# A change to a kernel

A Trainium2 kernel in raw Bass. Each change is traced through the code before it is run; then its result is given, and at the end why.

## The inputs

From the reference program:

~~~python
D_MODEL = 1024
BATCH = 1
SEQ = 256
DEPTH = 2
CHUNK = 64
EPS = 1e-6
NEG_INF = -1e30
HEAD_DIM = 64
N_Q_HEADS = 8
N_KV_HEADS = 2
Q_WIDTH = N_Q_HEADS * HEAD_DIM
KV_WIDTH = N_KV_HEADS * HEAD_DIM
WINDOW = 128
WINDOW_CHUNKS = WINDOW // CHUNK
ROPE_THETA = 500000.0
ROT_DIM = HEAD_DIM // 4
LRU_WIDTH = D_MODEL // 2
LRU_BLOCKS = 8
LRU_BLOCK = LRU_WIDTH // LRU_BLOCKS
CONV_WIDTH = 4
LRU_C = 8.0
IN_SPLITS = (Q_WIDTH, Q_WIDTH + KV_WIDTH, Q_WIDTH + 2 * KV_WIDTH, Q_WIDTH + 2 * KV_WIDTH + LRU_WIDTH)
IN_WIDTH = Q_WIDTH + 2 * KV_WIDTH + 2 * LRU_WIDTH
MIX_WIDTH = Q_WIDTH + LRU_WIDTH
SSM_GROUP = 16
SSM_GROUPS = D_MODEL // SSM_GROUP
SSM_STATE = 64
DT_MIN = 0.001
DT_MAX = 0.1
N_GROUPS = 4
EXPERTS_PER_GROUP = 4
N_EXPERTS = N_GROUPS * EXPERTS_PER_GROUP
TOP_K = 2
D_FF_EXPERT = 512
N_AB = (DEPTH + 1) // 2
N_C = DEPTH // 2
kernel_name = "hybrid_swa_rglru_s5_hmoe_block"
~~~

The reference program's inputs, by name, type and shape:

~~~text
x: float32 [1, 256, 1024]
c: float32 [1, 1024]
positions: int32 [1, 256]
ada_w: float32 [2, 1024, 6144]
ada_b: float32 [2, 6144]
norm_mix_g: float32 [2, 1024]
norm_ffn_g: float32 [2, 1024]
ab_w_in: float32 [1, 1024, 1792]
ab_sinks: float32 [1, 8]
ab_conv_w: float32 [1, 4, 512]
ab_conv_b: float32 [1, 512]
ab_gate_a_w: float32 [1, 8, 64, 64]
ab_gate_a_b: float32 [1, 512]
ab_gate_x_w: float32 [1, 8, 64, 64]
ab_gate_x_b: float32 [1, 512]
ab_lambda: float32 [1, 512]
ab_w_out: float32 [1, 1024, 1024]
s5_a_re: float32 [1, 64, 64]
s5_a_im: float32 [1, 64, 64]
s5_log_dt: float32 [1, 64]
s5_b_re: float32 [1, 64, 64, 16]
s5_b_im: float32 [1, 64, 64, 16]
s5_c_re: float32 [1, 64, 16, 64]
s5_c_im: float32 [1, 64, 16, 64]
s5_d: float32 [1, 64, 16]
s5_glu_w: float32 [1, 1024, 2048]
s5_glu_b: float32 [1, 2048]
moe_wg: float32 [2, 1024, 4]
moe_bg: float32 [2, 4]
moe_we: float32 [2, 1024, 4, 4]
moe_be: float32 [2, 4, 4]
moe_w1: float32 [2, 16, 1024, 512]
moe_w3: float32 [2, 16, 1024, 512]
moe_w2: float32 [2, 16, 512, 1024]
final_g: float32 [1024]
~~~

## The kernel

This version passes the check below. Parts that the changes do not touch are left out, as marked.

~~~python
from contextlib import ExitStack
import concourse.bass as bass
from concourse import mybir
F32 = mybir.dt.float32
I32 = mybir.dt.int32
ALU = mybir.AluOpType
ACT = mybir.ActivationFunctionType
AX = mybir.AxisListType
P = 128
D = 1024
T = 256
NB = T // P
KD = D // P
HALF = 512
CHUNK = 64
HEAD = 64
NQ, NKV = 8, 2
# ... lines 18 to 20 left out
LT = LRU // P
CONV = 4
IN_W = NQ * HEAD + 2 * NKV * HEAD + 2 * LRU
NG, EPG = 4, 4
# ... lines 25 to 29 left out
STATE, CH = 64, 16
NQT = 32
# ... lines 32 to 36 left out
ASLOTS = 2
ASLOT = 2048
N_WIN, N_WOUT, N_GLU = 4, 2, 4
PER_GROUP = 3 * EPG
N_MOE = NG * PER_GROUP
ADA_BASE = N_WIN + N_WOUT + N_MOE
GLU_BASE = ADA_BASE + 2
MOE_BASE = (N_WIN + N_WOUT, GLU_BASE + N_GLU)
# ... lines 45 to 58 stand in the diff
                  ("conv_w", CONV * LT), ("conv_b", LT), ("ga_b", LT), ("gx_b", LT), ("lam", LT)):
    ROWS[_name] = (_at, _n)
    _at += _n
N_ROWS = _at
# ... lines 63 to 66 left out
    def link(self, ins):
        ins.then_inc(self.sem, 1)
        self.n += 1
        self.eng.wait_ge(self.sem, self.off + self.n)
# ... lines 71 to 75 left out
def build(nc, a, out):
    ctx = ExitStack()
    with ctx:
# ... lines 79 to 81 left out
        def S(name):
            if name not in sems:
                sems[name] = ctx.enter_context(nc.semaphore(name))
            return sems[name]
        ring = sb("ring", [P, SLOTS, SLOT])
        x = sb("x", [P, NB, D])
        xhat = sb("xhat", [P, NB, D])
# ... lines 89 to 91 left out
        ident = sb("ident", [P, P])
        ones = sb("ones", [P, P])
        before = sb("before", [P, P])
        slot_no = sb("slot_no", [P, P])
        cols = sb("cols", [P, N_ROWS])
        mod = sb("mod", [P, 2, 6, KD])
        modA = sb("modA", [P, 4, KD])
        adab = sb("adab", [P, 2, 6 * KD])
        stat = sb("stat", [P, 8])
        condc = sb("condc", [P, KD])
        wr_sb = sb("wr_sb", [P, 2, KD, NG + NG * EPG])
        rb = sb("rb", [P, 2, NG + NG * EPG])
        rt = sb("rt", [P, 320])
        rti = sb("rti", [P, 2 + NG], I32)
# ... lines 106 to 109 left out
        bank = [PS[:, i, :] for i in range(8)]
        def w3(off, *dims):
            n = 1
            for d in dims:
                n *= d
            v = work[:, off:off + n]
            if len(dims) == 1:
                return v
# ... lines 118 to 124 stand in the diff
        crow = yg[0:KD, 0, P:2 * P]
        brow = yg[0:6 * KD, 1, 0:2 * P].rearrange("r (l p) -> r l p", l=2)
# ... lines 127 to 137 left out
        sink = w3(o, NQ); o += NQ
        sp = w3(o, 4, LT); o += 4 * LT
# ... lines 140 to 147 left out
        lr_t = xhat[:, 0, :].rearrange("p (k t) -> p k t", t=T)
# ... lines 149 to 167 left out
        Bl = w3(o, 2, NQT, CH)
        s5i = w3(o + 2 * NQT * CH, 3, P)
# ... lines 170 to 195 left out
        def col(name, k):
            at, n = ROWS[name]
# ... lines 198 to 203 stand in the diff
                v -= 16
            eng.wait_ge(S(f"loaded{n % SLOTS}"), v if i is None else v + i * (16 * PER_GROUP // SLOTS))
        def u3(n, c=HALF):
            return ring[:, n % SLOTS, :].rearrange("p (k c) -> p k c", c=c)
        ada_v = a["ada_w"].rearrange("l (k p) n -> l p k n", p=P)
# ... lines 209 to 216 left out
        @block.sync
# ... lines 218 to 224 stand in the diff
                m = n - SLOTS
                if m < 0:
                    return
                if m in reader:
                    sp_.wait_ge(S(reader[m][0]), reader[m][1])
                else:
                    L = int(m >= MOE_BASE[1])
                    w, e = ORDER[(m - MOE_BASE[L]) % PER_GROUP]
                    sp_.wait_ge(S(signal[w]), 16 * L + EPG * ((m - MOE_BASE[L]) // PER_GROUP) + e + 1)
            def send(n, src, c, width):
                free_slot(n)
                sp_.dma_start(u3(n, c)[:, :, 0:width], src).then_inc(S(f"loaded{n % SLOTS}"), 16)
            def send_expert(L, j, group):
                w, e = ORDER[j]
# ... lines 239 to 261 stand in the diff
                for j in range(SLOTS):
# ... lines 263 to 276 left out
                with sp_.If(n_over > 0):
# ... lines 278 to 284 left out
                    sp_.wait_ge(S(f"over_used{L}"), SLOTS + 3 * EPG)
                if L == 0:
                    glu = a["s5_glu_w"][0].rearrange("(k p) n -> p k n", p=P)
                    for j in range(A_UNITS - A_MOE):
                        if j == 2:
                            for jj, q in enumerate((0, 2, 1, 3)):
                                send(GLU_BASE + jj, glu[:, :, q * HALF:(q + 1) * HALF], HALF, HALF)
# ... lines 292 to 298 stand in the diff
                sp_.wait_ge(S("out_ready"), b + 1)
                sp_.dma_start(out[0, b * P:(b + 1) * P, :], xhat[:, b, :]).then_inc(S("out_stored"), 16)
            sp_.wait_ge(S("out_stored"), 16 * NB)
        @block.gpsimd
# ... lines 303 to 321 stand in the diff
            g.iota(slot_no[:, :], pattern=[[1, P]], base=0, channel_multiplier=0,
                   allow_small_or_imprecise_dtypes=True).then_inc(S("consts_ready"), 1)
            ch.link(g.memset(slot_hi[:, 0:64], 0.0))
# ... lines 325 to 330 left out
            ch.link(g.memset(gaw[:, :, :, :], 0.0))
            for v, name in enumerate(("ab_gate_a_w", "ab_gate_x_w")):
                src = a[name][0].rearrange("(k b) d e -> b d k e", b=2)
# ... lines 334 to 342 stand in the diff
            g.memset(CT[:, :, :, :], 0.0).then_inc(S("tables_zero"), 1)
# ... lines 344 to 347 left out
            for table in (1, 0):
# ... lines 349 to 351 left out
                for n_ in (1, 2, 4, 8):
# ... lines 353 to 363 left out
                    ch.link(g.tensor_tensor(w32(4), w32(0), w32(1), ALU.mult))
                    ch.link(g.tensor_tensor(w32(0), w32(2), w32(3), ALU.subtract))
# ... lines 366 to 372 stand in the diff
            pool.wait_ge(S("x_new"), 2)
            with pool.Fori(0, KD) as k:
                for j in range(2):
                    if j == 0:
                        pool.wait_ge(S("q_ready"), 1 + 2 * k)
                    else:
                        pool.wait_ge(S("q_ready"), 2 + 2 * k)
# ... lines 380 to 398 left out
        def _(act):
# ... lines 400 to 402 left out
            ch = Chain(act, S("act_order"))
# ... lines 404 to 409 left out
            for name, (at, n) in ROWS.items():
                dst = rows[at:at + n, :]
                if name == "s5d":
                    src = a["s5_d"][0].rearrange("(k g) c -> k (g c)", k=KD)
                elif name == "conv_w":
                    src = a["ab_conv_w"][0].rearrange("j (k p) -> (j k) p", p=P)
                else:
                    src = names[name][0].rearrange("(k p) -> k p", p=P)
# ... lines 418 to 441 stand in the diff
                else:
                    act.wait_ge(S("x_new"), n)
                s.activation(xhat[:, 0, :], x[:, 0, :], ACT.Square, accum_out=stat[:, 0:1]).then_inc(S("ss_act"), 1)
                act.wait_ge(S("var_ready"), n + 1)
                s.activation(stat[:, 4:6], stat[:, 2:4], ACT.Sqrt).then_inc(S("std_ready"), 1)
            def modulate(n):
                L, sec = n // 2, (SH_M if n % 2 == 0 else SH_F)
                act.wait_ge(S("modA_ready"), n + 1)
                for k in (0, 1, 4, 5):
                    act.wait_ge(S("xT_ps"), 4 * n + k // 2 + 1)
                    s.activation(hT[:, k, :], bank[k // 2][:, (k % 2) * T:(k % 2 + 1) * T], ACT.Identity, scale=modA[:, n, k:k + 1],
                                 bias=mod[:, L, sec, k:k + 1]).then_inc(S("hT_act"), 1)
            def gate_row(n):
                act.wait_ge(S("grow_ps"), n + 1)
                if n:
                    act.wait_ge(S("x_new"), n)
# ... lines 458 to 471 stand in the diff
            for b in range(NB):
                act.wait_ge(S("q_ps"), b + 1)
                s.activation(qkv[:, b, 0:HALF], bank[4 + b], ACT.Copy).then_inc(S("q_evac"), 1)
            act.wait_ge(S("xr_ps"), 1)
            s.activation(xr[:, 0:2, :], bank[0].rearrange("p (j t) -> p j t", j=2), ACT.Copy)
            act.wait_ge(S("xr_ps"), 2)
            s.activation(xr[:, 2:4, :], bank[1].rearrange("p (j t) -> p j t", j=2), ACT.Copy).then_inc(S("xr_ready"), 1)
# ... lines 479 to 485 stand in the diff
                act.wait_ge(S("s_less_m"), b + 1)
# ... lines 487 to 494 left out
            for f in range(6):
# ... lines 496 to 498 left out
                s.activation(PT[:, f % 2, :], bank[6 if f % 2 == 0 else 0], ACT.Copy).then_inc(S("pT_ready"), 1)
            act.wait_ge(S("pv_done"), 2)
            s.activation(mixT[:, 0:4, 0:P], bank[1].rearrange("p (i t) -> p i t", i=4), ACT.Copy)
# ... lines 502 to 507 stand in the diff
                             bias=col("ga_b", j))
# ... lines 509 to 514 left out
            for j in range(LT):
                s.activation(lr_t[:, j, :], lr_r[:, j, :], ACT.Tanh, scale=sp[:, 2, j:j + 1])
            for j in range(LT):
# ... lines 518 to 524 stand in the diff
                for u in range(2):
                    s.dma_start(Cn[:, v, :, u * 64:(u + 1) * 64],
                                a[name][0].rearrange("(k g) c p -> (g c) k p", k=KD)).then_inc(S("cn_in"), 16)
            act.wait_ge(S("s5_in"), 16 * 5)
# ... lines 529 to 539 left out
            for w in range(2):
                for hf in range(2):
                    act.wait_ge(S("ct_ps"), 2 * w + hf + 1)
                    for u in range(2):
                        pr_ = slice(u * 64, u * 64 + 64)
                        dst = CT[pr_, w, hf * 4:hf * 4 + 4, :].rearrange("p k (q g c) -> p (k q) g c", g=2, c=CH)[:, :, u, :]
                        src = bank[6][pr_, :].rearrange("p (k g c) -> p k g c", g=2, c=CH)[:, :, u, :]
# ... lines 547 to 596 left out
            def cur(k, m):
# ... lines 598 to 600 left out
                s.activation(dcur[:, m:m + 1], cols[:, bass.ds(k + ROWS["s5d"][0], 1)], ACT.Copy).then_inc(
# ... lines 602 to 605 left out
            cur(1, 1)
# ... lines 607 to 615 stand in the diff
                    cur((2 * kk + m + 2) % KD, m)
                    s.activation(actT[:, bass.ds(2 * kk + m, 1), :], yv[:, :].unsqueeze(1),
                                 ACT.Gelu_apprx_tanh).then_inc(S("act_ready"), 1)
# ... lines 619 to 625 left out
            act.dma_start(fing, a["final_g"].rearrange("(o n) -> o n", o=1).to_broadcast([P, D])).then_inc(S("fg_in"), 16)
            norm(4)
# ... lines 628 to 666 stand in the diff
                link(v.scalar_tensor_tensor(hi, turns, -TWO_PI[0], src, ALU.mult, ALU.add))
                link(v.scalar_tensor_tensor(hi, turns, -TWO_PI[1], hi, ALU.mult, ALU.add))
# ... lines 669 to 676 stand in the diff
                link(v.tensor_tensor_reduce(out=xhat[:, 1, :], in0=x[:, 1, :], in1=x[:, 1, :], scale=1.0, scalar=0.0,
# ... lines 678 to 682 left out
                for b in range(NB):
                    last = v.tensor_scalar(xhat[:, b, :], x[:, b, :], stat[:, 6 + b:7 + b], None, ALU.mult)
                    if n < 4:
                        last.then_inc(S("xhat_ready"), 1)
# ... lines 687 to 699 stand in the diff
                at = ROWS[("mix0", "ffn0", "mix1", "ffn1")[n]][0]
                v.scalar_tensor_tensor(modA[:, n, :], mod[:, L, sec, :], 1.0, cols[:, at:at + KD],
# ... lines 702 to 720 left out
            v.tensor_scalar(rope[:, 2, :], rope[:, 2, :], -1.0, PI / 2, ALU.mult, ALU.add).then_inc(S("rope_arg"), 1)
# ... lines 722 to 734 stand in the diff
            dve.wait_ge(S("rope_ready"), 1)
            for b in range(NB):
# ... lines 737 to 747 left out
                kh = qkv[:, b, NQ * HEAD:640].rearrange("p (g n) -> p g n", g=NKV)
# ... lines 749 to 756 stand in the diff
            link(v.tensor_scalar(sk.rearrange("p (r i) -> p r i", r=2), sink[:, :].rearrange("p (i r) -> p r i", r=2),
# ... lines 758 to 799 left out
            for b in range(NB):
# ... lines 801 to 805 left out
                link(v.tensor_tensor(den, den, smx[:, 2, b * NQ:(b + 1) * NQ], ALU.add))
# ... lines 807 to 813 stand in the diff
            link(v.tensor_tensor(lr_i, lr_i, xc[:, :, :], ALU.mult))
# ... lines 815 to 821 stand in the diff
            link(last)
# ... lines 823 to 829 stand in the diff
                        gr = grow[:, h * HALF:(h + 1) * HALF]
                        link(v.tensor_tensor(tmp[:, h, :], psum(b, h), gr, ALU.mult))
# ... lines 832 to 860 left out
            v.tensor_tensor(R[q, 11, :], R[q, 16, :], R[q, 14, :], ALU.mult).then_inc(S("s5_rows"), 1)
# ... lines 862 to 875 left out
            def ffn(L):
# ... lines 877 to 901 left out
                sel = rt[:, 96:128].rearrange("p (b g e) -> p b g e", b=NB, g=NG)
# ... lines 903 to 967 left out
                with dve.Fori(0, NG) as i:
# ... lines 969 to 973 left out
                    for e in range(EPG):
                        dve.wait_ge(S("sil_ready"), 1 + 16 * L + 4 * i + e + 1)
# ... lines 976 to 978 left out
                        v.scalar_tensor_tensor(he[:, :], sil[:, :], gcur[:, e:e + 1], bank[2 + e % 2],
# ... lines 980 to 993 stand in the diff
                if L == 0:
                    dve.wait_ge(S("mod1_evac"), 1 + NG)
                    m1 = mod[:, 1].rearrange("p s k -> p (s k)")
                    v.tensor_tensor(m1[:, 0:4 * A_MOE], m1[:, 0:4 * A_MOE], adab[:, 1, 0:4 * A_MOE],
                                    ALU.add).then_inc(S("mod_cols"), 1)
                    dve.wait_ge(S("mod_cols"), 3)
# ... lines 1000 to 1004 left out
                tmp = w3(W0 + NB * (NG + 1) * P, 2, HALF)
# ... lines 1006 to 1065 left out
                    v.tensor_tensor(f2(pr[:, 3, :]), bre, s_, ALU.mult).then_inc(S("bu_used"), 1)
# ... lines 1067 to 1081 left out
                    v.tensor_tensor(qq[j][:, 3, :], gg[:, 1, :], cs[:, j, 0, :], ALU.mult).then_inc(S("q_ready"), 1)
# ... lines 1083 to 1105 left out
            for b in range(NB):
                v.tensor_tensor(xhat[:, b, :], xhat[:, b, :], fing, ALU.mult).then_inc(S("out_ready"), 1)
# ... lines 1108 to 1114 stand in the diff
            def bcol(ap, n=P):
                return ap.to_broadcast([ap.shape[0], n])
# ... lines 1117 to 1139 stand in the diff
                    for kk in range(2):
# ... lines 1141 to 1147 left out
            def gate_row(n):
                L, sec = n // 2, (G_M if n % 2 == 0 else G_F)
                pe.wait_ge(S("mod_cols"), (2, 2, 4, 4)[n])
                for k in range(KD):
# ... lines 1152 to 1160 stand in the diff
                for k in range(KD):
                    last = mm(bank[4 + b], hT[:, k, b * P:(b + 1) * P], u3(0)[:, k, :], start=k == 0, stop=k == KD - 1)
                last.then_inc(S("q_ps"), 1)
            loaded(pe, 1)
            for b in range(NB):
                for k in range(KD):
# ... lines 1167 to 1172 stand in the diff
                return last
# ... lines 1174 to 1206 stand in the diff
            pe.wait_ge(S("gate_ready"), 1)
            for b in range(NB):
                n_k = P * (b + 1)
                for i in range(4):
                    for r in range(2):
# ... lines 1212 to 1215 left out
                            dst = PS[:, (4, 2)[r] + i // 2, (i % 2) * T:(i % 2 + 1) * T]
# ... lines 1217 to 1223 stand in the diff
            def turn_p(f):
# ... lines 1225 to 1233 left out
            def weigh(f):
                b, part = pieces[f]
                pe.wait_ge(S("pT_ready"), f + 1)
                for m, (hh, kb) in enumerate(part):
                    r, i = hh // 4, hh % 4
                    h = 2 * i + r
                    at = (NQ + NKV) * HEAD + (h // 4) * HEAD
# ... lines 1241 to 1250 left out
            for v_ in range(2):
                for j in range(LT):
# ... lines 1253 to 1259 stand in the diff
            pe.wait_ge(S("lru_ready"), 1)
# ... lines 1261 to 1307 left out
            def product_down(w, narrow, start, stop):
# ... lines 1309 to 1311 left out
                for h, c4 in steps:
                    at = (c4 % 2) * P + (c4 // 2) * 64 if narrow else c4 * P
# ... lines 1314 to 1317 left out
            def ffn(L):
# ... lines 1319 to 1356 left out
                with pe.Fori(0, NG) as i:
# ... lines 1358 to 1380 left out
                    for narrow, branch in ((True, is_narrow > 0), (False, is_narrow < 1)):
                        with pe.If(branch):
# ... lines 1383 to 1389 left out
                            pe.wait_ge(S("sil_ready"), 1 + e0 + 3)
                            pe.wait_ge(S("he_ready"), 1 + e0 + 3)
# ... lines 1392 to 1401 stand in the diff
                for _ in range(SLOTS):
                    pe.sem_inc(S(f"over_used{L}"), 1)
                pe.wait_ge(S("he_ready"), 1 + 16 * L + 16)
                pe.wait_ge(S("sil_ready"), 1 + 16 * L + 16)
# ... lines 1406 to 1468 left out
            with pe.Fori(0, KD // 2) as kk:
                for m, j in ((0, 0), (0, 1), (1, 0), (1, 1)):
# ... lines 1471 to 1475 left out
                    if j == 1:
                        fold_unit(m, 6, KD).then_inc(S("mod_ps"), 1)
                    pe.wait_ge(S("q_ready"), 2 + n + 1)
                    for w in range(4):
                        for q_ in range(2):
                            q4 = 2 * j + q_
                            last = mm(bank[4][32 * q4:32 * q4 + 32, 0:T], ccur[:, m, w // 2, 32 * q4:32 * q4 + 32],
                                      qq[j][:, w, q_ * T:(q_ + 1) * T], start=w == 0, stop=w == 3)
                    last.then_inc(S("q_used"), 1)
                    if j == 0:
                        pe.wait_ge(S(f"ada_ring{4 + m}"), 16 * 2 + 16 * (kk + 1))
                        fold_unit(m, 0, 6)
                    if j == 1:
                        pe.wait_ge(S("ada_act"), 4 * kk + 2 * m + 1)
                        for c4 in range(4):
                            last = mm(bank[5][:, c4:c4 + 1], arow[:, c4 * P:(c4 + 1) * P], ones[0:1, 0:1],
                                      start=True, stop=True)
                        last.then_inc(S("mod_ps"), 1)
            pe.wait_ge(S("yv_ready"), 1 + KD)
# ... lines 1495 to 1527 left out
~~~

## The check

Each version is built for the chip and then run in the instruction-level simulator with its race detector on. The run must end, and the outputs must be finite and agree with the reference within bounds. A version can fail by a data race, a semaphore race, a deadlock, NaN or inf, wrong values, a read of memory that it has not written, or a refusal by the build. The simulator fills memory that was never written with NaN and refuses most reads of bytes that still belong to an earlier tile.

## Change 1, to the kernel above

~~~diff
--- before.py
+++ after.py
@@ -45,14 +45,13 @@
 ORDER = [("w1", 0), ("w3", 0), ("w1", 1), ("w3", 1), ("w2", 0), ("w1", 2), ("w3", 2), ("w2", 1),
          ("w1", 3), ("w3", 3), ("w2", 2), ("w2", 3)]
 AT = {key: n for n, key in enumerate(ORDER)}
-A_HALVES = 24
 A_UNITS = 12
-RING_ADA = {0: (4, 0), 1: (5, 0), 2: (3, 0), 4: (4, 1), 5: (5, 1)}
-A_HALF0 = [2 * u + kh for u in range(A_UNITS) if u not in RING_ADA for kh in range(2)]
+ADA_SLOT = (4, 5, 3, "a", 4, 5, "a", 4, 5, "a", 4, 5)
+ADA_FIRST = 4
 A_MOE = 4
 SH_M, SC_M, G_M, SH_F, SC_F, G_F = range(6)
-PRIMED = dict.fromkeys(('bu_ready', 'q_used', 'yv_ready', 'q_ready', 'bu_used', 'he_ready', 'y_dve', 'mod1_evac', 'over_yg0', 'over_yg1', 'act_ready', 'heT_ready', 'y_act', 'sil_ready'), 1)
-PRIMED.update(q_used=2, q_ready=2)
+PRIMED = dict.fromkeys(('bu_ready', 'q_used', 'yv_ready', 'q_ready', 'bu_used', 'he_ready', 'y_dve', 'mod1_evac', 'over_yg0', 'over_yg1', 'act_ready', 'heT_ready', 'y_act', 'sil_ready', 'mod_ps'), 1)
+PRIMED.update(q_used=2, q_ready=2, gemv_done=2)
 ROWS = {}
 _at = 0
 for _name, _n in (("mix0", KD), ("ffn0", KD), ("mix1", KD), ("ffn1", KD), ("s5d", KD),
@@ -118,7 +117,10 @@
             names = " ".join("abcd"[:len(dims)])
             return v.rearrange(f"p ({names}) -> p {names}", **dict(zip("abcd", dims)))
         aring = w3(0, ASLOTS, ASLOT)
-        acc = w3(ASLOTS * ASLOT, 3, HALF)
+        acc = w3(ASLOTS * ASLOT, HALF)
+        arow0 = w3(ASLOTS * ASLOT + HALF, HALF)
+        condz = w3(ASLOTS * ASLOT, KD, 64)
+        sel = w3(ASLOTS * ASLOT + 2 * HALF, 32)
         W0 = ASLOTS * ASLOT + 3 * HALF
         T0 = WORK - 3 * 2 * KD * P - 5 * NQT
         rows = yg[0:N_ROWS, 0, 0:P]
@@ -198,6 +200,10 @@
             return cols[:, at + k:at + k + 1]
         def unit_dst(n):
             return ring[:, n % SLOTS, :]
+        def ada_unit(u):
+            if ADA_SLOT[u] == "a":
+                return aring.rearrange("p s (k c) -> p (s k) c", c=HALF)
+            return u3(ADA_SLOT[u])
         def loaded(eng, n, i=None):
             v = 16 * (n // SLOTS + 1)
             if n >= MOE_BASE[1] and (n - ADA_BASE) % SLOTS < 2:
@@ -218,7 +224,7 @@
         def _(sp_):
             reader = {0: ("q_ps", 2), 1: ("xr_ps", 1), 2: ("gate_ps", 1), 3: ("gate_ps", 2), 4: ("m_ps", 3),
                       5: ("m_ps", 4)}
-            reader.update({ADA_BASE + j: ("mod_ps", A_UNITS + A_MOE + 2 * (6 + j) + 1) for j in range(2)})
+            reader.update({ADA_BASE + j: ("mod_ps", PRIMED["mod_ps"] + A_MOE + 2 * (6 + j) + 1) for j in range(2)})
             reader.update({GLU_BASE + j: ("glu_ps", j + 1) for j in range(N_GLU)})
             signal = {"w1": "a_ps", "w3": "b_ps", "w2": "y_ps"}
             def free_slot(n):
@@ -239,23 +245,25 @@
                 sp_.dma_start(u3(MOE_BASE[L] + j, D if w == "w2" else FF), moe_src(L, w, group * EPG + e)).then_inc(
                     S(f"loaded{(MOE_BASE[L] + j) % SLOTS}"), 16)
             def send_ada(u):
-                slot = RING_ADA[u][0]
-                sp_.dma_start(u3(slot), ada_v[0, :, :, u * HALF:(u + 1) * HALF]).then_inc(S(f"ada_ring{slot}"), 16)
+                earlier = [m for m in range(u) if ADA_SLOT[m] == ADA_SLOT[u]]
+                if earlier:
+                    sp_.wait_ge(S("ada_used"), earlier[-1] + 1)
+                sp_.dma_start(ada_unit(u), ada_v[0, :, :, u * HALF:(u + 1) * HALF]).then_inc(
+                    S(f"ada_slot_{ADA_SLOT[u]}"), 16)
             win = a["ab_w_in"][0].rearrange("(k p) n -> p k n", p=P)
-            for u in (0, 1, 2):
+            for u in range(ADA_FIRST):
                 send_ada(u)
-            sp_.wait_ge(S("rows_in"), 16 * (len(ROWS) + 2))
             for j in range(N_WIN):
                 w = min(HALF, IN_W - j * HALF)
                 if j == 3:
-                    sp_.wait_ge(S("gemv_done"), 2)
                     send_ada(4)
-                    sp_.wait_ge(S("gemv_done"), 6)
+                    sp_.wait_ge(S("ada_used"), 3)
                 send(j, win[:, :, j * HALF:j * HALF + w], HALF, w)
-            send_ada(5)
+            for u in range(5, A_UNITS):
+                send_ada(u)
             wout = a["ab_w_out"][0].rearrange("(k p) n -> p k n", p=P)
             for j in range(N_WOUT):
-                sp_.wait_ge(S("gemv_done"), 2 * (4 + j) + 2)
+                sp_.wait_ge(S("ada_used"), A_UNITS - N_WOUT + j + 1)
                 send(N_WIN + j, wout[:, :, j * HALF:(j + 1) * HALF], HALF, HALF)
             for L in range(2):
                 n0 = MOE_BASE[L]
@@ -292,7 +300,7 @@
                         if j < 2:
                             free_slot(ADA_BASE + j)
                         else:
-                            sp_.wait_ge(S("mod_ps"), A_UNITS + A_MOE + 2 * (j - 2) + 1)
+                            sp_.wait_ge(S("mod_ps"), PRIMED["mod_ps"] + A_MOE + 2 * (j - 2) + 1)
                         sp_.dma_start(u3(ADA_BASE + j % 2), ada_v[1, :, :, (A_MOE + j) * HALF:(A_MOE + j + 1) * HALF]
                                       ).then_inc(S(f"ada_ring{4 + j % 2}"), 16)
             for b in range(NB):
@@ -303,19 +311,10 @@
         def _(pool):
             g = nc.gpsimd
             ch = Chain(pool, S("pool_order"))
+            ch.link(g.memset(condz[:, :, :], 0.0))
             ch.link(g.memset(ident[:, :], 0.0))
             g.affine_select(out=ident[:, :], in_=ident[:, :], compare_op=ALU.not_equal, fill=1.0, base=0,
                             pattern=[[-1, P]], channel_multiplier=1).then_inc(S("ident_ready"), 1)
-            def ada_load(h, j, wait):
-                L, r = h
-                if wait is not None:
-                    pool.wait_ge(S("gemv_done"), wait)
-                u, kh = r // 2, r % 2
-                pool.dma_start(aring[:, j % ASLOTS, :].rearrange("p (k c) -> p k c", c=HALF),
-                               ada_v[L, :, kh * 4:kh * 4 + 4, u * HALF:(u + 1) * HALF]).then_inc(
-                                   S(f"ada_in{j % ASLOTS}"), 16)
-            for j, r in enumerate(A_HALF0[:ASLOTS]):
-                ada_load((0, r), j, None)
             ch.link(g.memset(ones[:, :], 1.0))
             ch.link(g.affine_select(out=before[:, :], in_=ones[:, :], compare_op=ALU.is_gt, fill=0.0, base=0,
                                     pattern=[[1, P]], channel_multiplier=-1))
@@ -334,9 +333,26 @@
                 for b in range(2):
                     pool.dma_start(gaw[b * 64:(b + 1) * 64, v, :, b * 64:(b + 1) * 64], src[b]).then_inc(
                         S("gaw_in"), 16)
-            for j, r in enumerate(A_HALF0):
-                if j >= ASLOTS:
-                    ada_load((0, r), j, A_HALF0[j - ASLOTS] + 1)
+            pool.dma_start(rti[:, 0:NB], a["positions"][0].rearrange("(b p) -> p b", p=P),
+                           allow_slow_non_contiguous=True).then_inc(S("pos_in"), 16)
+            pool.dma_start(sink[:, :], a["ab_sinks"].to_broadcast([P, NQ])).then_inc(S("small_in"), 16)
+            for L in range(2):
+                pool.dma_start(wr_sb[:, L, :, 0:NG], a["moe_wg"][L].rearrange("(k p) g -> p k g", p=P)).then_inc(
+                    S("small_in"), 16)
+                pool.dma_start(wr_sb[:, L, :, NG:], a["moe_we"][L].rearrange("(k p) g e -> p k (g e)", p=P)).then_inc(
+                    S("small_in"), 16)
+                pool.dma_start(rb[:, L, 0:NG], a["moe_bg"][L:L + 1].to_broadcast([P, NG])).then_inc(S("small_in"), 16)
+                pool.dma_start(rb[:, L, NG:], a["moe_be"][L:L + 1].rearrange("l g e -> l (g e)").to_broadcast(
+                    [P, NG * EPG])).then_inc(S("small_in"), 16)
+            s5_rows = a["s5_a_re"][0].rearrange("(q g) p -> q (g p)", g=2)
+            pool.dma_start(s5i[0:NQT, 0, :], s5_rows).then_inc(S("s5_in"), 16)
+            pool.dma_start(s5i[0:NQT, 1, :], a["s5_a_im"][0].rearrange("(q g) p -> q (g p)", g=2)).then_inc(
+                S("s5_in"), 16)
+            pool.dma_start(s5i[0:NQT, 2, 0:2], a["s5_log_dt"][0].rearrange("(q g) -> q g", g=2)).then_inc(
+                S("s5_in"), 16)
+            for v, name in enumerate(("s5_b_re", "s5_b_im")):
+                pool.dma_start(Bl[:, v, :, :], a[name][0].rearrange("(q g) p c -> (g p) q c", g=2)).then_inc(
+                    S("s5_in"), 16)
             pool.wait_ge(S("lru_ready"), 1)
             pool.wait_ge(S("pv_done"), 6)
             g.memset(Bp[:, :, :, :], 0.0).then_inc(S("tables_zero"), 1)
@@ -366,7 +382,8 @@
                     ch.link(g.tensor_scalar(w32(1), w32(4), 2.0, None, ALU.mult))
             with pool.Fori(0, NG) as i:
                 for j in range(2):
-                    pool.wait_ge(S("gemv_done"), A_HALVES + j - ASLOTS + 1 + i * 2)
+                    pool.wait_ge(S("ada_used"), A_UNITS)
+                    pool.wait_ge(S("gemv_done"), PRIMED["gemv_done"] + j - 1 + i * 2)
                     src = ada_v[1, :, j * 4:j * 4 + 4, bass.ds(i * HALF, HALF)]
                     pool.dma_start(aring[:, j % ASLOTS, :].rearrange("p (k c) -> p k c", c=HALF), src).then_inc(
                         S(f"ada_in{j % ASLOTS}"), 16)
@@ -418,24 +435,10 @@
                 act.dma_start(dst, src).then_inc(S("rows_in"), 16)
             for L in range(2):
                 act.dma_start(brow[:, L, :], a["ada_b"][L].rearrange("(r p) -> r p", p=P)).then_inc(S("rows_in"), 16)
-            act.dma_start(rti[:, 0:NB], a["positions"][0].rearrange("(b p) -> p b", p=P),
-                          allow_slow_non_contiguous=True).then_inc(S("pos_in"), 16)
-            act.dma_start(sink[:, :], a["ab_sinks"].to_broadcast([P, NQ])).then_inc(S("small_in"), 16)
-            for L in range(2):
-                act.dma_start(wr_sb[:, L, :, 0:NG], a["moe_wg"][L].rearrange("(k p) g -> p k g", p=P)).then_inc(S("small_in"), 16)
-                act.dma_start(wr_sb[:, L, :, NG:], a["moe_we"][L].rearrange("(k p) g e -> p k (g e)", p=P)).then_inc(
-                    S("small_in"), 16)
-                act.dma_start(rb[:, L, 0:NG], a["moe_bg"][L:L + 1].to_broadcast([P, NG])).then_inc(S("small_in"), 16)
-                act.dma_start(rb[:, L, NG:], a["moe_be"][L:L + 1].rearrange("l g e -> l (g e)").to_broadcast(
-                    [P, NG * EPG])).then_inc(S("small_in"), 16)
-            s5_rows = a["s5_a_re"][0].rearrange("(q g) p -> q (g p)", g=2)
-            s.dma_start(s5i[0:NQT, 0, :], s5_rows).then_inc(S("s5_in"), 16)
-            s.dma_start(s5i[0:NQT, 1, :], a["s5_a_im"][0].rearrange("(q g) p -> q (g p)", g=2)).then_inc(S("s5_in"), 16)
-            s.dma_start(s5i[0:NQT, 2, 0:2], a["s5_log_dt"][0].rearrange("(q g) -> q g", g=2)).then_inc(S("s5_in"), 16)
-            for v, name in enumerate(("s5_b_re", "s5_b_im")):
-                s.dma_start(Bl[:, v, :, :], a[name][0].rearrange("(q g) p c -> (g p) q c", g=2)).then_inc(S("s5_in"), 16)
             act.wait_ge(S("c_ps"), 1)
-            s.activation(condc[:, :], bank[2][:, 0:KD], ACT.Silu).then_inc(S("cond_ready"), 1)
+            ch.link(s.activation(condc[:, :], bank[2][:, 0:KD], ACT.Silu))
+            act.wait_ge(S("pool_order"), 1)
+            s.activation(condz[:, :, 32], condc[:, :], ACT.Copy).then_inc(S("cond_ready"), 1)
             def norm(n):
                 if n == 0:
                     act.wait_ge(S("x_in"), 16)
@@ -458,14 +461,18 @@
                 s.activation(grow[:, 0:HALF], bank[4], ACT.Copy)
                 s.activation(grow[:, HALF:], bank[5], ACT.Copy).then_inc(S("grow_ready"), 1)
             norm(0)
-            act.wait_ge(S("cols_ps"), 1)
-            ch.link(s.activation(cols[:, :], bank[0][:, 0:N_ROWS], ACT.Copy))
-            s.activation(adab[:, :, :], bank[1][:, 0:12 * KD].rearrange("p (l n) -> p l n", l=2), ACT.Copy).then_inc(
+            act.wait_ge(S("c_ps"), 2)
+            ch.link(s.activation(cols[:, :], bank[4][:, 0:N_ROWS], ACT.Copy))
+            s.activation(adab[:, :, :], bank[5][:, 0:12 * KD].rearrange("p (l n) -> p l n", l=2), ACT.Copy).then_inc(
                 S("cols_ready"), 1)
+            def rows_out(done):
+                act.wait_ge(S("ada_used"), done)
+                s.activation(arow0, bank[7], ACT.Copy).then_inc(S("ada_rows"), 1)
+            rows_out(ADA_FIRST)
             modulate(0)
             act.wait_ge(S("rope_arg"), 1)
             s.activation(rope[:, 4:6, :], rope[:, 2:4, :], ACT.Sin).then_inc(S("rope_ready"), 1)
-            act.wait_ge(S("sp_arg"), 1)
+            act.wait_ge(S("rope_arg"), 2)
             ch.link(s.activation(sp[:, 1, :], sp[:, 0, :], ACT.Exp))
             ch.link(s.activation(sp[:, 1, :], sp[:, 1, :], ACT.Ln, bias=1.0))
             s.activation(sp[:, 1, :], sp[:, 1, :], ACT.Copy).then_inc(S("sp_ln"), 1)
@@ -479,7 +486,7 @@
             act.wait_ge(S("gate_ps"), 2)
             s.activation(gate[:, :, :], PS[:, 2:4, :].rearrange("p b (j t) -> p (b j) t", j=2),
                          ACT.Gelu_apprx_tanh).then_inc(S("gate_ready"), 1)
-            act.wait_ge(S("qT_ps"), 1)
+            act.wait_ge(S("q_ps"), 3)
             s.activation(qT[:, :, :], PS[:, 4:6, :].rearrange("p b (j t) -> p (b j) t", j=2), ACT.Copy).then_inc(
                 S("qT_ready"), 1)
             for b in range(NB):
@@ -502,6 +509,7 @@
             act.wait_ge(S("pv_done"), 6)
             s.activation(mixT[:, 0:4, P:T], bank[4].rearrange("p (i t) -> p i t", i=4), ACT.Copy).then_inc(
                 S("attn_ready"), 1)
+            rows_out(A_UNITS)
             act.wait_ge(S("lru_ps"), 1)
             for j in range(LT):
                 s.activation(lr_r[:, j, :], PS[:, 2 + j // 2, (j % 2) * T:(j % 2 + 1) * T], ACT.Sigmoid,
@@ -518,7 +526,7 @@
                 last = s.activation(lr_u[:, j, :], lr_r[:, j, :], ACT.Exp, scale=sp[:, 3, j:j + 1])
             last.then_inc(S("lru_a"), 1)
             act.wait_ge(S("lru_b2"), 1)
-            s.activation(lr_t[:, :, :], lr_t[:, :, :], ACT.Sqrt).then_inc(S("lru_sq"), 1)
+            s.activation(lr_t[:, :, :], lr_t[:, :, :], ACT.Sqrt).then_inc(S("lru_a"), 1)
             gate_row(0)
             act.wait_ge(S("lru_ready"), 1)
             for v, name in enumerate(("s5_c_re", "s5_c_im")):
@@ -607,9 +615,9 @@
             with act.Fori(0, KD // 2) as kk:
                 for m in range(2):
                     t = 2 * kk + m
-                    act.wait_ge(S("mod_ps"), A_UNITS + A_MOE + 2 * t + 1)
+                    act.wait_ge(S("mod_ps"), PRIMED["mod_ps"] + A_MOE + 2 * t + 1)
                     s.activation(arow, bank[7][0:1, :], ACT.Copy).then_inc(S("ada_act"), 1)
-                    act.wait_ge(S("mod_ps"), A_UNITS + A_MOE + 2 * t + 2)
+                    act.wait_ge(S("mod_ps"), PRIMED["mod_ps"] + A_MOE + 2 * t + 2)
                     s.activation(mod[:, 1].rearrange("p s k -> p (s k)")[:, bass.ds(4 * t + 4 * A_MOE, 4)],
                                  bank[5][:, 0:4], ACT.Copy).then_inc(S("ada_act"), 1)
                     act.wait_ge(S("yv_ready"), 2 * kk + m + 2)
@@ -628,39 +636,26 @@
         @block.vector
         def _(dve):
             v = nc.vector
-            for name in ('yv_ready', 'q_ready', 'bu_used', 'he_ready', 'y_dve', 'mod1_evac', 'over_yg0', 'over_yg1'):
+            for name in ('yv_ready', 'q_ready', 'bu_used', 'he_ready', 'y_dve', 'mod1_evac', 'over_yg0', 'over_yg1',
+                         'gemv_done'):
                 dve.sem_inc(S(name), PRIMED[name])
             ch = Chain(dve, S("dve_order"))
             link = ch.link
-            def gemv(r, j, use, done):
-                dve.wait_ge(S(f"ada_in{j % ASLOTS}"), use)
-                fold(r, aring[:, j % ASLOTS, :].rearrange("p (k c) -> p k c", c=HALF), done)
-            def fold(r, w, done):
-                u, kh = r // 2 % 3, r % 2
-                if kh:
+            def gemv(j, use, done):
+                dve.wait_ge(S(f"ada_in{j}"), use)
+                w = aring[:, j, :].rearrange("p (k c) -> p k c", c=HALF)
+                if j:
                     dve.wait_ge(S("gemv_done"), done)
                 for kk in range(4):
-                    k = kh * 4 + kk
+                    k = j * 4 + kk
                     if k == 0:
-                        ins = v.tensor_scalar(acc[:, u, :], w[:, kk, :], condc[:, k:k + 1], None, ALU.mult)
+                        ins = v.tensor_scalar(acc, w[:, kk, :], condc[:, k:k + 1], None, ALU.mult)
                     else:
-                        ins = v.scalar_tensor_tensor(acc[:, u, :], w[:, kk, :], condc[:, k:k + 1], acc[:, u, :],
-                                                     ALU.mult, ALU.add)
+                        ins = v.scalar_tensor_tensor(acc, w[:, kk, :], condc[:, k:k + 1], acc, ALU.mult, ALU.add)
                     if kk < 3:
                         link(ins)
                     else:
                         ins.then_inc(S("gemv_done"), 1)
-            def gemv0(lo, hi):
-                for r in range(lo, hi):
-                    if r % 2 == 0 and r // 2 >= 3:
-                        dve.wait_ge(S("mod_ps"), r // 2 - 2)
-                    if r // 2 in RING_ADA:
-                        slot, turn = RING_ADA[r // 2]
-                        dve.wait_ge(S(f"ada_ring{slot}"), 16 * (turn + 1))
-                        fold(r, u3(slot)[:, 4 * (r % 2):4 * (r % 2) + 4, :], r)
-                    else:
-                        j = A_HALF0.index(r)
-                        gemv(r, j, 16 * (j // ASLOTS + 1), r)
             def reduce_angle(src, turns, lo, hi):
                 link(v.tensor_scalar(turns, src, 1.0 / (2 * PI), MAGIC, ALU.mult, ALU.add))
                 link(v.tensor_scalar(turns, turns, -MAGIC, None, ALU.add))
@@ -669,8 +664,10 @@
                 link(v.scalar_tensor_tensor(hi, turns, -TWO_PI[2], hi, ALU.mult, ALU.add))
                 link(v.tensor_scalar(hi, hi, 3.1415925, -3.1415925, ALU.min, ALU.max))
                 link(v.scalar_tensor_tensor(lo, hi, -1.0, hi, ALU.mult, ALU.max))
-            dve.wait_ge(S("cond_ready"), 1)
-            gemv0(0, 6)
+            dve.wait_ge(S("ident_ready"), 1)
+            link(v.tensor_tensor(sel, ident[:, 0:32], ident[:, 32:64], ALU.add))
+            link(v.tensor_tensor(sel, sel, ident[:, 64:96], ALU.add))
+            link(v.tensor_tensor(sel, sel, ident[:, 96:P], ALU.add))
             def norm(n):
                 if n == 0:
                     dve.wait_ge(S("x_in"), 16)
@@ -687,13 +684,14 @@
                     else:
                         link(last)
             norm(0)
-            gemv0(6, 8)
             dve.wait_ge(S("cols_ready"), 1)
             def mod_evac(lo, hi):
-                dve.wait_ge(S("mod_ps"), hi)
-                v.tensor_tensor(mod[:, 0].rearrange("p s k -> p (s k)")[:, 4 * lo:4 * hi],
-                                bank[7][:, 4 * lo:4 * hi], adab[:, 0, 4 * lo:4 * hi], ALU.add).then_inc(
-                                    S("mod_cols"), 1)
+                dve.wait_ge(S("ada_cols_ps"), 1 if lo == 0 else 2)
+                src = bank[6 if lo == 0 else 7][:, 0:4 * (hi - lo)]
+                units = lambda ap: ap.rearrange("p (u c) -> p u c", c=4)
+                v.tensor_tensor(units(mod[:, 0].rearrange("p s k -> p (s k)")[:, 4 * lo:4 * hi]),
+                                src.rearrange("p (c u) -> p u c", c=4), units(adab[:, 0, 4 * lo:4 * hi]),
+                                ALU.add).then_inc(S("mod_cols"), 1)
                 dve.wait_ge(S("mod_cols"), 1 if lo == 0 else 2)
             def mod_scale(n, done=True):
                 L, sec = n // 2, (SC_M if n % 2 == 0 else SC_F)
@@ -722,13 +720,12 @@
             at, n = ROWS["lam"]
             lam = cols[:, at:at + n]
             link(v.scalar_tensor_tensor(sp[:, 2, :], lam, -1.0, lam, ALU.mult, ALU.max))
-            v.tensor_scalar(sp[:, 0, :], sp[:, 2, :], -1.0, None, ALU.mult).then_inc(S("sp_arg"), 1)
+            v.tensor_scalar(sp[:, 0, :], sp[:, 2, :], -1.0, None, ALU.mult).then_inc(S("rope_arg"), 1)
             link(v.tensor_scalar(sp[:, 3, :], lam, -1.0, 0.0, ALU.mult, ALU.max))
             dve.wait_ge(S("sp_ln"), 1)
             link(v.tensor_tensor(sp[:, 1, :], sp[:, 1, :], sp[:, 3, :], ALU.add))
             v.tensor_scalar(sp[:, 2, :], sp[:, 1, :], 8.0, None, ALU.mult)
             v.tensor_scalar(sp[:, 3, :], sp[:, 1, :], -8.0, None, ALU.mult).then_inc(S("sp_ready"), 1)
-            gemv0(8, 14)
             dve.wait_ge(S("kv_ps"), 1)
             link(v.tensor_copy(qkv[:, :, HALF:768], bank[6].rearrange("p (b n) -> p b n", b=NB)))
             dve.wait_ge(S("q_evac"), 2)
@@ -749,8 +746,7 @@
                 v.tensor_copy(k2[:, b, :].rearrange("p (g u n) -> p g u n", g=NKV, u=2),
                               kh.unsqueeze(2).to_broadcast([P, NKV, 2, HEAD])).then_inc(S("rope_done"), 1)
                 dve.wait_ge(S("rope_done"), b + 1)
-            gemv0(14, 18)
-            dve.wait_ge(S("kT_ps"), 1)
+            dve.wait_ge(S("kv_ps"), 2)
             v.tensor_copy(kT[:, :, :], bank[6].rearrange("p (g t) -> p g t", g=NKV)).then_inc(S("kT_ready"), 1)
             dve.wait_ge(S("small_in"), 16 * 9)
             sk = smx[:, 4, 0:NQ]
@@ -807,7 +803,6 @@
                 link(v.reciprocal(den, den))
                 v.tensor_tensor(pp[:, :, 0:n_k], pp[:, :, 0:n_k], den.unsqueeze(2).to_broadcast([P, NQ, n_k]),
                                 ALU.mult).then_inc(S("p_ready"), 1)
-            gemv0(18, 24)
             mod_evac(4, 12)
             mod_scale(1)
             dve.wait_ge(S("lru_a"), 1)
@@ -815,7 +810,7 @@
             link(v.tensor_tensor(lr_r, lr_u, lr_u, ALU.mult))
             v.scalar_tensor_tensor(lr_t.rearrange("p k t -> p (k t)"), lr_r.rearrange("p k t -> p (k t)"), 1.0,
                                    lr_t.rearrange("p k t -> p (k t)"), ALU.add, ALU.mult).then_inc(S("lru_b2"), 1)
-            dve.wait_ge(S("lru_sq"), 1)
+            dve.wait_ge(S("lru_a"), 2)
             link(v.tensor_tensor(lr_i, lr_i, lr_t, ALU.mult))
             for j in range(LT):
                 last = v.tensor_tensor_scan(lr_r[:, j, :], lr_u[:, j, :], lr_i[:, j, :], 0.0, ALU.mult, ALU.add)
@@ -823,7 +818,7 @@
             v.tensor_tensor(mixT[:, 4:8, :], lr_r, gate[:, :, :], ALU.mult).then_inc(S("lru_ready"), 1)
             def residual(n, waits, psum):
                 dve.wait_ge(S("grow_ready"), n + 1)
-                tmp = acc
+                tmp = xhat[:, 0, :].rearrange("p (h n) -> p h n", h=2)
                 for b in range(NB):
                     for h in range(2):
                         dve.wait_ge(S(waits), (2 * b + h + 1) + 4 * (n // 2))
@@ -980,14 +975,14 @@
                                                ALU.mult, ALU.mult).then_inc(S("he_ready"), 1)
                         if L == 0 and e < 2:
                             if e == 0:
-                                dve.wait_ge(S("mod_ps"), A_UNITS + i)
-                            gemv(e, e, 16 + 16 * len(A_HALF0) // ASLOTS + i * 16, A_HALVES + e + 2 * i)
+                                dve.wait_ge(S("mod_ps"), PRIMED["mod_ps"] + i)
+                            gemv(e, 16 + i * 16, PRIMED["gemv_done"] + e + 2 * i)
                     hg_evac(i + 1)
                     dve.wait_ge(S("y_ps"), 16 * L + 4 * i + 4)
                     v.tensor_scalar(yg[:, bass.ds(i, 1), HALF:], bank[5].unsqueeze(1), gcur[:, EPG + 1:EPG + 2], None,
                                     ALU.mult).then_inc(S("y_dve"), 1)
                     if L == 0:
-                        dve.wait_ge(S("mod_ps"), A_UNITS + 1 + i)
+                        dve.wait_ge(S("mod_ps"), PRIMED["mod_ps"] + 1 + i)
                         v.tensor_copy(mod[:, 1].rearrange("p s k -> p (s k)")[:, bass.ds(i * 4, 4)],
                                       bank[7][:, 64:68]).then_inc(S("mod1_evac"), 1)
                 ch.leave(NG)
@@ -1108,7 +1103,7 @@
         @block.tensor
         def _(pe):
             mm = nc.tensor.matmul
-            for name in ('bu_ready', 'q_used'):
+            for name in ('bu_ready', 'q_used', 'mod_ps'):
                 pe.sem_inc(S(name), PRIMED[name])
             def tr(dst, src, n=P):
                 return nc.tensor.transpose(dst, src, ident[0:n, 0:n])
@@ -1117,23 +1112,33 @@
             pe.wait_ge(S("c_in"), 16)
             pe.wait_ge(S("ident_ready"), 1)
             tr(bank[2][:, 0:KD], crow, KD).then_inc(S("c_ps"), 1)
-            pe.wait_ge(S("rows_in"), 16 * (len(ROWS) + 2))
-            tr(bank[0][:, 0:N_ROWS], rows, N_ROWS)
-            tr(bank[1][:, 0:6 * KD], brow[:, 0, :], 6 * KD)
-            tr(bank[1][:, 6 * KD:12 * KD], brow[:, 1, :], 6 * KD).then_inc(S("cols_ps"), 1)
             pe.wait_ge(S("consts_ready"), 2)
-            pe.wait_ge(S("pool_order"), 3)
-            def mod_cols(u, at):
+            pe.wait_ge(S("pool_order"), 4)
+            pe.wait_ge(S("cond_ready"), 1)
+            pe.wait_ge(S("dve_order"), 3)
+            def mod_cols(at):
                 for c4 in range(4):
-                    last = mm(bank[7][:, at + c4:at + c4 + 1], acc[:, u % 3, c4 * P:(c4 + 1) * P], ones[:, 0:1],
+                    last = mm(bank[7][:, at + c4:at + c4 + 1], acc[:, c4 * P:(c4 + 1) * P], ones[:, 0:1],
                               start=True, stop=True)
                 last.then_inc(S("mod_ps"), 1)
-            def mod0(lo, hi):
-                if lo:
-                    pe.wait_ge(S("mod_cols"), 1)
+            def ada(lo, hi):
                 for u in range(lo, hi):
-                    pe.wait_ge(S("gemv_done"), 2 * u + 2)
-                    mod_cols(u, 4 * u)
+                    slot = ADA_SLOT[u]
+                    pe.wait_ge(S(f"ada_slot_{slot}"), 16 * (ADA_SLOT[:u].count(slot) + 1))
+                    if u == ADA_FIRST:
+                        pe.wait_ge(S("ada_rows"), 1)
+                    for k in range(KD):
+                        j = k % 4
+                        last = mm(bank[7][32 * j:32 * j + 32, :], condz[:, k, 32 - u:64 - u], ada_unit(u)[:, k, :],
+                                  start=u in (0, ADA_FIRST) and k < 4, stop=u in (ADA_FIRST - 1, A_UNITS - 1) and k >= 4)
+                    last.then_inc(S("ada_used"), 1)
+            def ada_cols(lo, hi):
+                pe.wait_ge(S("ada_rows"), 1 if lo == 0 else 2)
+                n = hi - lo
+                for c4 in range(4):
+                    last = mm(bank[6 if lo == 0 else 7][:, c4 * n:(c4 + 1) * n], arow0[:, c4 * P:(c4 + 1) * P],
+                              sel[:, lo:hi], start=True, stop=True)
+                last.then_inc(S("ada_cols_ps"), 1)
             def turn_x(n):
                 pe.wait_ge(S("xhat_ready"), 2 * n + 2)
                 for c in range(4):
@@ -1152,9 +1157,14 @@
                     last = mm(bank[4 + k // 4][:, (k % 4) * P:(k % 4 + 1) * P], bcol(mod[:, L, sec, k:k + 1]),
                               ident[:, :], start=True, stop=True)
                 last.then_inc(S("grow_ps"), 1)
-            pe.wait_ge(S("cols_ready"), 1)
+            ada(0, 2)
             turn_x(0)
-            mod0(0, 4)
+            ada(2, ADA_FIRST)
+            pe.wait_ge(S("rows_in"), 16 * (len(ROWS) + 2))
+            tr(bank[4][:, 0:N_ROWS], rows, N_ROWS)
+            tr(bank[5][:, 0:6 * KD], brow[:, 0, :], 6 * KD)
+            tr(bank[5][:, 6 * KD:12 * KD], brow[:, 1, :], 6 * KD).then_inc(S("c_ps"), 1)
+            ada_cols(0, ADA_FIRST)
             hT_ready(0)
             loaded(pe, 0)
             for b in range(NB):
@@ -1167,6 +1177,7 @@
                     last = mm(bank[6][:, b * 256:(b + 1) * 256], hT[:, k, b * P:(b + 1) * P], u3(1)[:, k, 0:256],
                               start=k == 0, stop=k == KD - 1)
             last.then_inc(S("kv_ps"), 1)
+            ada(4, 6)
             def feature_tile(dst, w):
                 for k in range(KD):
                     last = mm(dst, w[:, k, :], hT[:, k, :], start=k == 0, stop=k == KD - 1)
@@ -1174,33 +1185,32 @@
             for j in range(LT):
                 at = 768 + j * P
                 if j == 2:
-                    mod0(4, 6)
                     loaded(pe, 2)
                 w = u3(at // HALF)[:, :, at % HALF:at % HALF + P]
                 last = feature_tile(bank[j // 2][:, (j % 2) * T:(j % 2 + 1) * T], w)
                 if j % 2:
                     last.then_inc(S("xr_ps"), 1)
+                    ada(6 + j // 2, 7 + j // 2)
             for j in range(LT):
                 at = 1280 + j * P
-                if j < 2:
-                    mod0(6 + j, 7 + j)
                 if j == 2:
                     loaded(pe, 3)
                 w = u3(at // HALF)[:, :, at % HALF:at % HALF + P]
                 last = feature_tile(bank[2 + j // 2][:, (j % 2) * T:(j % 2 + 1) * T], w)
                 if j % 2:
                     last.then_inc(S("gate_ps"), 1)
+                    ada(8 + j // 2, 9 + j // 2)
             for b in range(NB):
                 pe.wait_ge(S("rope_done"), b + 1)
                 for t in range(4):
                     last = tr(bank[4 + t // 2][:, (t % 2) * T + b * P:(t % 2) * T + (b + 1) * P],
                               qkv[:, b, t * P:(t + 1) * P])
                 if b == NB - 1:
-                    last.then_inc(S("qT_ps"), 1)
+                    last.then_inc(S("q_ps"), 1)
                 for g in range(NKV):
                     last = tr(bank[6][:, g * T + b * P:g * T + (b + 1) * P], k2[:, b, g * P:(g + 1) * P])
                 if b == NB - 1:
-                    last.then_inc(S("kT_ps"), 1)
+                    last.then_inc(S("kv_ps"), 1)
             pe.wait_ge(S("qT_ready"), 1)
             pe.wait_ge(S("kT_ready"), 1)
             pe.wait_ge(S("xr_ready"), 1)
@@ -1217,7 +1227,7 @@
                         pp = slice(64 * r, 64 * r + 64)
                         last = mm(dst, qT[pp, i, b * P:(b + 1) * P], kT[pp, h // 4, 0:n_k], start=True, stop=True)
                 last.then_inc(S("s_ps"), 1)
-            mod0(8, 9)
+            ada(10, 12)
             f = 0
             pieces = [(0, [(hh, 0) for hh in range(0, 4)]), (0, [(hh, 0) for hh in range(4, 8)])]
             pieces += [(1, [(hh, kb) for hh in (2 * m, 2 * m + 1) for kb in range(2)]) for m in range(4)]
@@ -1253,7 +1263,7 @@
                     last = mm(PS[:, (2, 5)[v_] + j // 2, (j % 2) * T:(j % 2 + 1) * T], gaw[:, v_, j, :], xc[:, j, :],
                               start=True, stop=True)
             last.then_inc(S("lru_ps"), 1)
-            mod0(9, 12)
+            ada_cols(ADA_FIRST, A_UNITS)
             pe.wait_ge(S("lru_ri"), 1)
             pe.wait_ge(S("attn_ready"), 1)
             gate_row(0)
@@ -1392,10 +1402,10 @@
                             gather(i + 1)
                             down(3, narrow)
                     if L == 0:
-                        pe.wait_ge(S("gemv_done"), A_HALVES + 2 + 2 * i)
+                        pe.wait_ge(S("gemv_done"), PRIMED["gemv_done"] + 2 + 2 * i)
                         pe.wait_ge(S("mod_cols"), 2)
                         pe.wait_ge(S("mod1_evac"), 1 + i)
-                        mod_cols(0, 64)
+                        mod_cols(64)
                 pe.wait_ge(S("over_known"), L + 1)
                 n_over = pe.value_load(rti[0:1, 0:1], min_val=0, max_val=T)
                 pe.wait_ge(S("y_ps"), 16 * (L + 1))
~~~

### Trace

1. Hunks in order.
 - Constants: `ADA_SLOT` replaces `RING_ADA`; `PRIMED` gains `mod_ps` 1 and `gemv_done` 2.
 - Buffers: `acc` shrinks to 512; `arow0`, `condz` and `sel` are added in `work`.
 - `ada_unit` helper is added.
 - SP: `mod_ps` thresholds change; `send_ada` now increments `ada_slot_*` and waits on `ada_used`.
 - Pool: `condz` memset first; `ada_load` removed; small loads moved here from ACT; the `gemv_done` wait is shifted.
 - ACT: `condz` column 32, `c_ps` 2, `rows_out`; `rope_arg`, `q_ps` and `lru_a` replace the old semaphores.
 - DVE: first-layer gemv removed, `sel` built, `mod_evac` reads banks 6 or 7, residual `tmp` moves to `xhat`.
 - PE: `ada` and `ada_cols` on bank 7, cols transposes in banks 4 and 5, shifted `gemv_done`.

2. Layout. `acc` and `condz` both start at 4096 and hold 512 elements (`KD*64`). `arow0` covers 4608 to 5119 and `sel` 5120 to 5151, below `W0` = 5632. Does the alias of `acc` and `condz` race? The first `gemv` write is in `ffn(0)`, after `mod_evac(4,12)` waited `ada_cols_ps` 2, which PE raises after its last `ada` matmul. The alias is ordered.

3. Who writes `condz` and `sel` before PE reads them? Pool links run in the order condz, ident, ones, before, so `pool_order` 4 covers all of them. ACT waits `pool_order` 1, writes `condz[:, :, 32]` and raises `cond_ready`. The three printed links that build `sel` follow `ident_ready`, and PE waits `dve_order` 3. The `sel = rt[...]` inside DVE's `ffn` is local to that function. Every first read has a wait.

4. Arithmetic of `ada`. For u=0, `condz[:, k, 32:64]` puts the condition in column 0; u=5 uses 27:59 and column 5; u=11 uses 21:53 and column 11. The output goes to row 32j+u of quadrant j = k%4. Does `start` for one quadrant wipe another? The Trainium skill's PSUM page states that a clear covers the bank times the quadrants written, so each quadrant's group stands alone. Units 0 and 4 set `start` for k<4. Unit 4 first waits `ada_rows` 1, so rows 0 to 3 have been copied out. Every row of bank 7 is written, zeros included.

5. `ada_cols`: `sel[p,m]` is 1 where p%32 = m, so `sel[:, lo:hi]` sums the four quadrants. Column c4*n+u in PSUM is read as "(c u) -> u c" and lands at 4u+c in `mod`. For lo=4, n=8 and 32 columns of bank 7 are used, after ACT copied it at `ada_used` 12. The mapping is right.

6. First-layer slots. SP sends units 0 to 3 freely. Unit 4 waits `ada_used` 1; `send(3)` waits 3, unit 2 having left slot 3. Units 5, 6, 7, 8, 9, 10, 11 wait 2, 4, 5, 6, 7, 8, 9. The two wout loads wait 11 and 12, matching units 10 and 11 in slots 4 and 5. PE consumes 0-1, 2-3, 4-5, then 6, 7, 8, 9, then 10-11. When unit 6 is needed, `ada_used` is already 6, so its wait of 4 passes. Unit 11 needs only 9. No cycle appears here.

7. Merged semaphores. `c_ps` goes 1 then 2 on PE; `q_ps` 3 and `kv_ps` 2 follow earlier increments of the same queue; `rope_arg` 2 follows 1 on DVE; `lru_a` 2 follows 1 on ACT. SP's `("q_ps", 2)` still means two. Each count has one printed incrementing engine.

8. Banks 4 and 5 for the cols transposes: ACT reads them after `c_ps` 2. The q matmuls write them after `hT_ready(0)`, behind `modulate(0)` and DVE's use of `cols`. Bank 6's column read by `mod_evac(0,4)` also precedes `modA_ready`. Bank 2, reused by `turn_x`, is covered by `cond_ready`. These reuses are ordered.

9. Second-layer gemv counts. Pool waits `gemv_done` 1 and 2 at i=0, both met by the priming, and 3 and 4 at i=1. DVE raises 3 and 4 at i=0; PE waits 4, then 6, ending at 10. DVE's `mod_ps` wait is 1 at i=0 and 4 at i=3; PE reaches 5. `ada_in` waits are 16+16i, since the first-layer loads on it are gone. These were rebased consistently.

10. The same question for `ada_ring4` and `ada_ring5`: were the waits rebased when the first-layer loads left them? In the old code units 0 and 4 raised `ada_ring4` to 32, and units 1 and 5 raised `ada_ring5` to 32. The new `send_ada` increments `S(f"ada_slot_{ADA_SLOT[u]}")` instead. The printed increments that remain are SP's eight second-layer loads on `f"ada_ring{4 + j % 2}"`, which bring each semaphore to 64 at most. `PRIMED` has no entry for either.

11. The consumer is unchanged: `pe.wait_ge(S(f"ada_ring{4 + m}"), 16 * 2 + 16 * (kk + 1))`. At kk=0, m=0 it asks for 48; at kk=1, 64; at kk=2, 80; at kk=3, 96. On the first trip, SP has sent j=0 to `ada_ring4` (value 16) and j=1 to `ada_ring5` (16). For j=2, SP waits `mod_ps` 1 + 4 + 0 + 1 = 6. Before this loop `mod_ps` is 1 + 4 = 5. The sixth increment is `fold_unit(m, 6, KD).then_inc(S("mod_ps"), 1)` at j==1, after the j==0 wait for 48. So PE waits for 48 while SP waits for PE, with the semaphore at 16. Even with SP free, 80 could never be reached. The old base of 32 made 48 exactly right on this trip.

12. Could a left-out line supply 32? The old passing count already came to 32 + 16 = 48 from printed DMAs alone, and the diff adds no other increment. None is in view.

13. Remaining places. Residual's `tmp` in `xhat[:, 0, :]`: `lr_t` there was last read by a linked DVE multiply, and the next norm's Square waits `x_new`. The small loads on Pool keep their semaphores and totals: `small_in` is 1 + 8 = 9 transfers, `s5_in` 5. The semaphore names grow by seven and lose six, so the total moves by one.

14. The first-layer rewrite holds together. The stale base in the S5 loop's `ada_ring` wait stops PE on its first trip on every schedule, SP then waits on `mod_ps`, and the other engines follow. The forecast is a hang.

Verdict before the run: it deadlocks (chance of passing: 3 in 100).

### Result

The version deadlocked.

~~~text
DeadlockException: Deadlock detected!
simulate(): machine quiescent with 41 timeline(s) still parked — deadlock:
  core 0 I-1099: parked on SemWait { wait: SyncWait { sync_type: semaphore, id: 128, ant_name: Some("mod_ps"), wait_mode: sem_ge_reg, wait_value: None, wait_reg: Some("Activation_tmp_1096") }, receive_overhead_ns: 8 }
  core 0 I-264: parked on SemWait { wait: SyncWait { sync_type: semaphore, id: 128, ant_name: Some("mod_ps"), wait_mode: sem_ge_imm, wait_value: Some(6), wait_reg: None }, receive_overhead_ns: 0 }
  core 0 I-3911: parked on SemWait { wait: SyncWait { sync_type: semaphore, id: 126, ant_name: Some("ada_ring4"), wait_mode: sem_ge_reg, wait_value: None, wait_reg: Some("PE_tmp_3908") }, receive_overhead_ns: 29 }
[cut]
~~~

## Trying a fix

Steps 10 and 11 found it. I-3911 is PE's `ada_ring4` wait; I-264 asks `mod_ps` for 6, step 11's SP wait for j=2, and I-1099 is ACT's register wait on it. The message is cut. The repair drops the base `16 * 2`; both rings share that line.

~~~diff
--- before.py
+++ after.py
@@ -1494,5 +1494,5 @@
                     last.then_inc(S("q_used"), 1)
                     if j == 0:
-                        pe.wait_ge(S(f"ada_ring{4 + m}"), 16 * 2 + 16 * (kk + 1))
+                        pe.wait_ge(S(f"ada_ring{4 + m}"), 16 * (kk + 1))
                         fold_unit(m, 0, 6)
                     if j == 1:
~~~

The wait becomes 16, 32, 48 and 64 for each ring, exactly the four second-layer loads SP issues, and each later load is held until the previous unit has been read. No count is overtaken and no space is added. What remains is a second fault hidden behind the hang: a data race around `tmp` in `xhat`, or a stale count in left-out lines. The printed uses look ordered, so a pass is likely. Chance of passing: 83 in 100.

The patched version passed the check.

The pass confirms that, in the simulator, the remaining loads meet the waits of 16 to 64 and that the check finds no second fault behind the hang; the patched version was not run on a chip. The patch cures the fault: it changes only the stale base, adds no order and gives up no part of the change. The other hunks ran together, so none is proven alone.

## Why change 1 failed

The rule that decides the case comes from the code and the run: a wait for at least a count never passes when that count cannot be reached before it. Before the change, the first-layer loads on `ada_ring4` and `ada_ring5` supplied the base `16 * 2`. A chip would hang too, since the loads that would lift the count lie behind PE's own wait (not run); the Trainium skill's page on hangs lists unsatisfiable semaphore waits as a cause.

The trace in hindsight. The forecast was right, and steps 10 and 11 decided it. Step 1 is off in a detail that does not bear on the verdict: it puts `ada_cols` on bank 7, but `bank[6 if lo == 0 else 7]` sends its first call to bank 6, as step 8 has it. Step 12 met the doubt over left-out lines with the old count, and the deadlock bears it out: no unseen line supplied the missing 32. The pass of the patched version also supports, for the check, the closures of steps 2 to 9 on aliasing, banks, slots and rebased counts.

To carry over. When loads move from a semaphore to a new one, recompute every remaining absolute wait on the old semaphore, including those in unchanged loops, from the increments still left on it. Compare the first and last trips with the count that can be reached by then.
